# A change to a kernel

A Trainium2 kernel in raw Bass. Each change is traced through the code before it is run; then its result is given, and at the end why.

## The inputs

From the reference program:

~~~python
D_MODEL = 1024
BATCH = 1
SEQ = 512
DEPTH = 1
RET_HEADS = 4
RET_DK = 128
RET_DV = 256
RET_CHUNK = 128
ROPE_BASE = 10000.0
ATT_PATTERNS = ((128, 1), (512, 4), (2048, 16))
ATT_GROUPS = 3
ATT_HEADS_PER_GROUP = 4
ATT_HEADS = ATT_GROUPS * ATT_HEADS_PER_GROUP
ATT_DH = 128
ATT_QBLOCK = 128
REL_BUCKETS = 32
REL_MAX_EXACT = REL_BUCKETS // 2
REL_MAX_DIST = 2048
N_EXPERTS = 32
TOP_K = 4
D_EXPERT = D_MODEL
SWIGLU_LIMIT = 7.0
SWIGLU_ALPHA = 1.702
MOE_BLOCK = 128
EPS = 1e-6
GN_EPS = 1e-5
RET_QK_W = RET_HEADS * RET_DK
RET_V_W = RET_HEADS * RET_DV
ATT_W = ATT_HEADS * ATT_DH
ATT_OUT_W = ATT_HEADS_PER_GROUP * ATT_DH
IN_SPLITS = (RET_QK_W, RET_QK_W, RET_V_W, RET_V_W, ATT_W, ATT_W, ATT_W, D_MODEL, D_MODEL)
IN_W = 9728
MIX_WIDTH = D_MODEL
DA_HEADS = 4
DA_QK_DIM = 64
DA_V_DIM = 2 * DA_QK_DIM
DA_WIDTH = DA_HEADS * DA_V_DIM
GLA_HEADS = 4
GLA_V_DIM = 64
GLA_K_DIM = GLA_V_DIM // 2
GLA_WIDTH = GLA_HEADS * GLA_V_DIM
GLA_GATE_RANK = 16
GLA_GATE_NORM = 16.0
def setup_inputs(seed=0):
    out = dict(first_inputs(seed))
    for name, value in second_inputs(seed + 1).items():
        if name != "x":
            out[name + "_2"] = value
    for name, value in third_inputs(seed + 2).items():
        if name != "x":
            out[name + "_3"] = value
    return out
def setup_inputs(seed=0):
    import zlib
    import numpy as np
    out = dict(_drawn_inputs(seed))
    spreads = {}
    factors = {'b_mlp1': 5.074,
     'b_mlp2': 5.02,
     'rwkv_k_k_3': 6.966,
     'rwkv_ln_w_3': 8.0,
     'rwkv_ln_b_3': 8.0,
     'norm_final_3': 2.692}
    for name, (base, spread) in spreads.items():
        noise = np.random.default_rng([zlib.crc32(name.encode()), seed]).standard_normal(out[name].shape)
        drawn = base * np.exp(spread * noise) if base else spread * noise
        out[name] = jnp.asarray(drawn.astype(out[name].dtype))
    for name, factor in factors.items():
        out[name] = (out[name] * factor).astype(out[name].dtype)
    return out
~~~

## The kernel

This version passes the check below. Parts that the changes do not touch are left out, as marked.

~~~python
import math
from contextlib import ExitStack
import numpy as np
import concourse.bass as bass
from concourse import mybir
F32 = mybir.dt.float32
F32R = mybir.dt.float32r
I32 = mybir.dt.int32
ALU = mybir.AluOpType
ACT = mybir.ActivationFunctionType
AX = mybir.AxisListType.X
P = 128
# ... lines 13 to 15 left out
KD = D // P
# ... lines 17 to 35 left out
        first, _ = self.span.get(stage, (n, n))
# ... lines 37 to 40 left out
def columns(w, *spans):
    width = sum(n for _, n in spans)
    parts, at = [], 0
# ... lines 44 to 51 left out
class Kit:
    def __init__(self, nc, ctx, A, out, stream):
        self.nc, self.ctx, self.A, self.out, self.stream, self.scoped = nc, ctx, A, out, stream, []
# ... lines 55 to 59 left out
        self.ps = ctx.enter_context(nc.psum_tensor("psum", [P, 8, 512], F32))
        self.landed = [self.sem(f"slot{i}_landed") for i in range(RING)]
# ... lines 62 to 66 left out
        self.chunk_used = self.sem("chunk_used")
# ... lines 68 to 75 left out
    def sb(self, ctx, name, shape, dt=F32):
        return ctx.enter_context(self.nc.sbuf_tensor(name, shape, dt))
    def sem(self, name):
        sem = self.ctx.enter_context(self.nc.semaphore(name))
        self.scoped.append(sem)
        return sem
# ... lines 82 to 102 left out
    def dve_link(self, ins):
        self.dve_order_n += 1
        ins.then_inc(self.dve_order, 1)
        self.nc.vector.wait_ge(self.dve_order, self.dve_order_n)
    def slot(self, n, width=512):
        return self.ring[:, n % RING, :].rearrange("p (k n) -> p k n", n=width)
# ... lines 109 to 113 left out
    def refill(self, sp, first, last):
        for n in range(first, last):
            if n + RING < len(self.stream.chunks):
                sp.wait_ge(self.chunk_used, n + 1)
# ... lines 118 to 120 left out
    def use_T(self, pe, n, width, tile, src, out, last, m=P, sub=slice(None), nk=KD):
        w = self.slot(n, width)
# ... lines 123 to 125 left out
        if last:
            ins.then_inc(self.chunk_used, 1)
        return ins
def linear(K, stage, kind, src, per_unit, act=None, dve=None, act_runs_ahead=2):
    nc = K.nc
    first, last = K.stream.span[stage]
    units = (last - first) // per_unit
    assert units * per_unit == last - first
# ... lines 134 to 140 left out
    ahead = SplitAhead(K, last)
    with nc.Block() as block:
        @block.sync
        def _(sp):
            K.refill(sp, first, last)
        @block.gpsimd
        def _(po):
            ahead.low_ahead(po)
        @block.tensor
        def _(pe):
            for j in range(units):
# ... lines 152 to 155 left out
                total = sum(K.stream.chunks[first + j * per_unit + c][0][3].shape[1] for c in range(per_unit))
                for c in range(per_unit):
# ... lines 158 to 165 left out
                    w = K.slot(n, width)
                    for t in range(NT):
                        for k in range(nk):
                            ins = nc.tensor.matmul(out[:, t, 0:width], src[:, k0 + k, t * P:(t + 1) * P], w[:, k, :],
                                                   start=(k0 + k == 0), stop=(k0 + k == total - 1))
                    ins.then_inc(K.chunk_used, 1)
                    k0 += nk
        if act:
            @block.scalar
            def _(sc):
                for j in range(units):
                    sc.wait_ge(K.chunk_used, first + (j + 1) * per_unit)
# ... lines 178 to 185 stand in the diff
                for j in range(units):
                    if act:
                        ve.wait_ge(K.act_evac, act0 + j + 1)
                    ve.wait_ge(K.chunk_used, first + (j + 1) * per_unit)
                    dve(j, unit_banks(j)).then_inc(K.dve_evac, 1)
# ... lines 191 to 195 left out
class SplitAhead:
    def __init__(self, K, n):
        self.K, self.nc = K, K.nc
        self.next = n if n in K.split_no and n not in K.split_early else None
        if self.next is not None:
# ... lines 201 to 206 left out
    def wait_free(self, eng, n, place):
        if place == 0 and self.K.split_no[n]:
            eng.wait_ge(self.K.first_used, self.K.split_no[n])
        if place == 1 and self.K.split_no[n]:
            eng.wait_ge(self.K.chunk_used, n)
# ... lines 212 to 216 left out
    def make_high(self, sc, n, place):
        raw, high, _ = self.views(n, place)
        self.K.wait_chunk(sc, n)
        self.wait_free(sc, n, place)
        self.nc.scalar.activation(high, raw, ACT.Copy).then_inc(self.K.rounded, 1)
    def make_low(self, po, n, place):
# ... lines 223 to 235 stand in the diff
        self.begun = self.first in K.split_early
# ... lines 237 to 248 stand in the diff
        width = self.K.stream.chunks[n][0][0]
        return self.K.w[:, place, :, :].rearrange("p s (k n) -> p s k n", n=width)
    def used(self, ins, place):
        ins.then_inc(self.K.chunk_used if place else self.K.first_used, 1)
    def rows(self, out, x, w, r0, nr, opens, closes):
# ... lines 254 to 261 left out
        for r0, nr, place in self.halves[n]:
# ... lines 263 to 270 left out
def split_rows(K, name, src, pair):
    nc = K.nc
    rounded = K.sem(f"{name}_rounded")
    with nc.Block() as block:
        @block.scalar
        def _(sc):
            for k in range(0, KD, 2):
                nc.scalar.activation(pair[:, 0, k:k + 2, :], src[:, k:k + 2, :], ACT.Copy).then_inc(rounded, 1)
# ... lines 279 to 284 left out
def linear_split(K, stage, kind, src, per_unit, act=None, dve=None, act_runs_ahead=2, paired=True):
    nc = K.nc
    first, last = K.stream.span[stage]
    units = (last - first) // per_unit
    assert units * per_unit == last - first and (paired or kind == "N")
# ... lines 290 to 296 left out
    with ExitStack() as ctx:
        W = SplitWeights(K, stage)
# ... lines 299 to 306 left out
        total = at
        order = [(n, place) for n in range(first, last) for _, _, place in W.halves[n]]
        per = len(order) // units
        if not paired:
            parts = K.sb(ctx, f"{stage}_a", [P, 2, 2, 2, S], F32R)
            a_high, a_split = K.sem(f"{stage}_a_high"), K.sem(f"{stage}_a_split")
        def split_source(eng, i):
            n, place = order[i]
            r, nr = rows_of[n, place]
            high = parts[:, place, 0, 0:nr, :]
            if eng is nc.scalar:
                W.wait_free(eng, n, place)
                eng.activation(high, src[:, r:r + nr, :], ACT.Copy).then_inc(a_high, 1)
            else:
                eng.wait_ge(a_high, i + 1)
                eng.tensor_tensor(parts[:, place, 1, 0:nr, :], src[:, r:r + nr, :], high.bitcast(F32), ALU.subtract)\
                    .then_inc(a_split, 1)
        def take_units(eng, take):
            for j in range(units + 1):
                for i in range(per):
# ... lines 327 to 333 stand in the diff
                        take(j - 1)
        with nc.Block() as block:
            @block.sync
            def _(sp):
                K.refill(sp, first, last)
# ... lines 339 to 342 left out
            def _(pe):
                for j in range(units):
# ... lines 345 to 347 left out
                    for i in range(j * per, (j + 1) * per):
# ... lines 349 to 359 left out
                        else:
                            pe.wait_ge(a_split, i + 1)
                            x = parts[:, place, :, 0:nr, :]
                        for t in range(NT):
                            for k in range(nr):
                                for a, b in ((0, 0), (1, 0), (0, 1)):
                                    ins = nc.tensor.matmul(out[:, t, 0:width], x[:, a, k, t * P:(t + 1) * P],
                                                           w[:, b, k, :], start=(r + k + a + b == 0),
                                                           stop=(r + k == total - 1 and b == 1))
                        W.used(ins, place)
            @block.scalar
            def _(sc):
                def take(j):
                    sc.wait_ge(K.chunk_used, first + (j + 1) * per_unit)
                    if dve and j >= act_runs_ahead:
# ... lines 375 to 381 stand in the diff
                    def take(j):
                        if act:
                            ve.wait_ge(K.act_evac, act0 + j + 1)
                        ve.wait_ge(K.chunk_used, first + (j + 1) * per_unit)
                        dve(j, unit_banks(j)).then_inc(K.dve_evac, 1)
# ... lines 387 to 391 left out
def load_columns(K, name, vectors, ctx):
# ... lines 393 to 399 left out
    turned, copied = K.sem(f"{name}_turned"), K.sem(f"{name}_copied")
    with nc.sbuf_tensor(f"{name}_rows", [P, P], F32) as raw:
        with nc.Block() as block:
# ... lines 403 to 412 left out
            def _(ve):
                ve.wait_ge(turned, 1)
                nc.vector.tensor_copy(cols[:, :], K.ps[:, 0, 0:r]).then_inc(copied, 1)
    return cols, at
def modulation(K, stage, c_cols, bias, gates, scale1, shift1, scale2, shift2, g1, g2):
# ... lines 418 to 427 stand in the diff
        diag = K.sb(ctx, f"{stage}_diag", [P, 4, P])
        cols = K.sb(ctx, f"{stage}_cols", [P, 6, KD])
        with nc.Block() as block:
            @block.sync
            def _(sp):
                K.load(sp, brow[0:12, :], bias.rearrange("(s n) -> s n", n=512))
# ... lines 434 to 436 left out
                    sp.dma_start(K.x[:, :, :], K.x_source).then_inc(K.x_loaded, 16)
                K.refill(sp, first, last)
                if K.x_source is not None:
                    sp.wait_ge(K.x_loaded, 16)
                    K.x_source = None
# ... lines 442 to 449 stand in the diff
            @block.tensor
# ... lines 451 to 477 stand in the diff
                    K.dve_link(nc.vector.tensor_tensor(diag[:, :, :], out.rearrange("p (k q) -> p k q", q=P),
                                                       K.ident[:, :].unsqueeze(1).to_broadcast([P, 4, P]), ALU.mult))
                    K.dve_link(nc.vector.tensor_reduce(cols[:, sec, half * 4:half * 4 + 4], diag[:, :, :], AX,
                                                       ALU.add))
                    nc.vector.tensor_copy(sg[:, 0:1], cols[:, sec, 0:1]).then_inc(evac, 1)
                for scale, shift, g, sec in ((scale1, shift1, g1, 0), (scale2, shift2, g2, 3)):
                    K.dve_link(nc.vector.tensor_copy(shift, cols[:, sec, :]))
                    K.dve_link(nc.vector.scalar_tensor_tensor(scale, cols[:, sec + 1, :], 1.0, g, ALU.add, ALU.mult))
# ... lines 486 to 563 left out
def add_residual(K, stage, src, per_unit, gate=None):
    nc = K.nc
    def dve(j, banks):
        x = K.x[:, :, j * 512:(j + 1) * 512]
        if gate is not None:
            g = gate[:, j * 512:(j + 1) * 512].unsqueeze(1).to_broadcast([P, NT, 512])
            K.dve_link(nc.vector.tensor_tensor(banks, banks, g, ALU.mult))
        return nc.vector.tensor_tensor(x, banks, x, ALU.add)
    linear_split(K, stage, "N", src, per_unit, dve=dve, paired=False)
RH, RDK, RDV = 4, 128, 256
# ... lines 574 to 609 left out
def retention(K, pair, retT):
    nc, A = K.nc, K.A
    first, _ = K.stream.span["ret"]
# ... lines 613 to 616 left out
    with ExitStack() as ctx:
# ... lines 618 to 623 left out
        W = SplitWeights(K, "ret")
# ... lines 625 to 630 left out
        ps = K.ps
        with nc.Block() as block:
# ... lines 633 to 682 left out
            def _(sc):
                W.act_high(sc, first, 0)
                W.act_high(sc, first, 1)
                for h in range(RH):
                    W.act_high(sc, first + 3 * h + 1, 0)
                    W.act_high(sc, first + 3 * h + 1, 1)
                    sc.wait_ge(K.chunk_used, first + 3 * h + 1)
                    if h:
                        sc.wait_ge(rot_done, h)
                    nc.scalar.activation(raw[:, :, :], ps[:, 0:2, :], ACT.Copy).then_inc(raw_done, 1)
                    W.act_high(sc, first + 3 * h + 2, 0)
                    W.act_high(sc, first + 3 * h + 2, 1)
                    sc.wait_ge(K.chunk_used, first + 3 * h + 2)
                    if h:
                        sc.wait_ge(y_done, h)
                    nc.scalar.activation(v[:, :, :].rearrange("p t n -> p (t n)"),
                                         ps[:, 4:6, :].rearrange("p t n -> p (t n)"), ACT.Copy).then_inc(raw_done, 1)
                    sc.wait_ge(K.chunk_used, first + 3 * h + 3)
                    if h:
                        sc.wait_ge(ret_done, h)
                    nc.scalar.activation(sg[:, :, :].rearrange("p t n -> p (t n)"),
                                         ps[:, 6:8, :].rearrange("p t n -> p (t n)"), ACT.Sigmoid).then_inc(g_done, 1)
                    if h < RH - 1:
# ... lines 706 to 713 stand in the diff
                    nc.scalar.activation(retT[:, 2 * h:2 * h + 2, :], ps[:, 0:2, :], ACT.Copy).then_inc(out_done, 1)
            @block.vector
            def _(ve):
                ve.wait_ge(K.loads, K.loads_n)
                for h in range(RH):
                    ve.wait_ge(raw_done, 2 * h + 1)
                    K.dve_link(nc.vector.tensor_tensor(t1[:, :, :], raw[:, :, :],
                                                       cos[:, :].unsqueeze(1).to_broadcast([P, 2, S]), ALU.mult))
# ... lines 722 to 724 left out
                    K.dve_link(nc.vector.tensor_tensor(qk[:, :, :], ps[:, 2:4, :],
                                                       sin[:, :].unsqueeze(1).to_broadcast([P, 2, S]), ALU.mult))
# ... lines 727 to 754 left out
def sigmoid_gate(K, stage, pair, dst):
    linear_split(K, stage, "T", pair, 1,
           act=lambda j, banks: K.nc.scalar.activation(dst[:, 2 * j:2 * j + 2, :], banks, ACT.Sigmoid))
def bias_tables(K, name, rel, hot_dram, jobs, heads):
    nc = K.nc
    row_done, ready, copied = K.sem(f"{name}_row"), K.sem(f"{name}_ready"), K.sem(f"{name}_copied")
    written, loads0 = [K.sem(f"{name}_written{i}") for i in range(2)], K.loads_n
    scratch = nc.dram_tensor(f"{name}_rows", (len(jobs), P * 1024), F32, kind="Internal").ap()
    with ExitStack() as ctx:
        rb = K.sb(ctx, f"{name}_rel", [33, heads])
        rbb = K.sb(ctx, f"{name}_relb", [33, heads, P])
        hot = K.sb(ctx, f"{name}_hot", [33, hot_dram.shape[1]])
        row = K.sb(ctx, f"{name}_rowb", [P, 2, 1024])
        with nc.Block() as block:
            @block.sync
            def _(sp):
                K.load(sp, rb[0:32, :], rel)
                K.load(sp, hot[:, :], hot_dram)
                for i, (_, _, w, _, _, _) in enumerate(jobs):
                    sp.wait_ge(copied, i + 1)
# ... lines 775 to 784 left out
            def _(ve):
# ... lines 786 to 788 left out
                nc.vector.tensor_copy(rbb[:, :, :], rb[:, :].unsqueeze(2).to_broadcast([33, heads, P]))\
                    .then_inc(ready, 1)
                for i, (_, _, w, _, _, _) in enumerate(jobs):
# ... lines 792 to 795 left out
                    nc.vector.tensor_copy(row[:, i % 2, 0:w],
                                          K.ps[:, b:b + 2, :].rearrange("p a n -> p (a n)")[:, 0:w]).then_inc(copied, 1)
            @block.tensor
            def _(pe):
                pe.wait_ge(ready, 2)
                for i, (head, q0, w, _, _, _) in enumerate(jobs):
                    if i >= 4:
                        pe.wait_ge(copied, i - 3)
# ... lines 804 to 808 left out
def dilated(K, pair, attT, T0, T12):
    nc = K.nc
    first, _ = K.stream.span["att"]
    names = "proj scores softmax transposed pT av norm oT copied summed maxed".split()
    proj, scores, softmax, transposed, p_ready, av, norm, o_turned, copied, biased, maxed = (
        K.sem(f"att_{n}") for n in names)
    scale = float(P) ** -0.5
    ps = K.ps
    with ExitStack() as ctx:
        qk = K.hT[:, 0:6, :]
        W = SplitWeights(K, "att")
# ... lines 820 to 825 left out
        with nc.Block() as block:
# ... lines 827 to 830 left out
            def _(pe):
# ... lines 832 to 840 left out
                def turn_output(u):
                    pe.wait_ge(norm, u + 1)
                    if u:
                        pe.wait_ge(copied, u)
                    nc.tensor.transpose(ps[:, 7, 0:P], o[:, :], K.ident[:, :]).then_inc(o_turned, 1)
                for h in range(AH):
                    n = first + 5 * h
                    if h:
                        pe.wait_ge(copied, 4 * h)
# ... lines 850 to 889 left out
            def _(sc):
# ... lines 891 to 893 left out
                def take_output(u):
                    sc.wait_ge(o_turned, u + 1)
                    nc.scalar.activation(attT[:, u // 4, u % 4::4], ps[:, 7, 0:P], ACT.Copy).then_inc(copied, 1)
                highs(first)
                for h in range(AH):
                    n = first + 5 * h
                    for g in range(AG):
                        highs(n + g + 1)
                        sc.wait_ge(K.chunk_used, n + g + 1)
                        if h:
                            sc.wait_ge(scores, 4 * h)
                        nc.scalar.activation(qk[:, 2 * g:2 * g + 2, :], ps[:, 2 * g:2 * g + 2, :], ACT.Copy)\
                            .then_inc(proj, 1)
                    highs(n + 4)
                    sc.wait_ge(K.chunk_used, n + 4)
                    nc.scalar.activation(v[:, 1:3, :, :],
                                         ps[:, 6:8, :].rearrange("p a (b g n) -> p g (a b) n", g=2, n=P), ACT.Copy)\
                        .then_inc(proj, 1)
                    sc.wait_ge(K.chunk_used, n + 5)
                    nc.scalar.activation(v[:, 0, :, :].rearrange("p b c -> p (b c)"), ps[:, 0, :], ACT.Copy)\
                        .then_inc(proj, 1)
# ... lines 915 to 922 stand in the diff
                        nc.scalar.activation(s[:, u % 2, :], s[:, u % 2, :], ACT.Exp, bias=nm[:, u % 2:u % 2 + 1],
                                             scale=1.0, accum_out=l[:, u % 2:u % 2 + 1]).then_inc(softmax, 1)
                        sc.wait_ge(transposed, u + 1)
                        if u:
                            sc.wait_ge(av, u)
                        nc.scalar.activation(pT[:, :], ps[:, 4:6, :].rearrange("p a n -> p (a n)")[:, 0:6 * P],
                                             ACT.Copy).then_inc(p_ready, 1)
# ... lines 930 to 1095 left out
class Experts:
    def __init__(self, K, bufs):
        self.K, self.nc, self.B = K, K.nc, bufs
# ... lines 1099 to 1110 left out
        self.first = K.stream.span["moe"][0]
# ... lines 1112 to 1115 left out
    def act_high(self, sc, u, j):
# ... lines 1117 to 1119 left out
        self.nc.scalar.activation(self.B["high"][:, j % HALVES, :], self.raw(j), ACT.Copy).then_inc(self.high, 1)
    def act_first_high(self, sc, j):
        self.K.wait_chunk(sc, self.first + j // 2)
        self.nc.scalar.activation(self.B["high"][:, j, :], self.raw(j), ACT.Copy).then_inc(self.high, 1)
# ... lines 1124 to 1135 left out
    def dve_pick(self, ve, v, first=False):
# ... lines 1137 to 1146 left out
    def dve_stage(self, ve, v, first=False):
# ... lines 1148 to 1172 left out
    def dve_unit(self, ve, u, ahead=True):
# ... lines 1174 to 1232 left out
    def pool_gather(self, po, v, first=False):
# ... lines 1234 to 1257 left out
    def pool_unit(self, po, u, ahead=True):
# ... lines 1259 to 1263 left out
    def act_xe(self, sc, v):
        sc.wait_ge(self.x_turned, v + 1)
        self.nc.scalar.activation(self.B["xe"][:, 0, :, :].rearrange("p k n -> p (k n)"),
                                  self.K.ps[:, 4:6, :].rearrange("p a n -> p (a n)"), ACT.Copy).then_inc(self.xe_high, 1)
    def act_unit(self, sc, u, ahead=True):
# ... lines 1269 to 1276 left out
        def turned(c):
            sc.wait_ge(self.a_turned, u * 4 + (c + 5))
            nc.scalar.activation(B["aT"][:, 0, 2 * c:2 * c + 2, :].rearrange("p a b -> p (a b)"),
                                 self.K.ps[:, 3, 0:256], ACT.Copy).then_inc(self.aT_high, 1)
# ... lines 1281 to 1296 left out
    def pe_place(self, pe, v, first=False):
# ... lines 1298 to 1312 left out
    def pe_unit(self, pe, u, ahead=True):
        nc, ps, B = self.nc, self.K.ps, self.B
# ... lines 1315 to 1356 left out
def mixture(K, posm, gate, gsplit, units, rows, gates_f):
    nc, A, ring = K.nc, K.A, K.stream
    first, last = ring.span["moe"]
# ... lines 1360 to 1362 left out
    loads0, after = K.loads_n, SplitAhead(K, last)
    with ExitStack() as ctx:
        sb = lambda name, shape, dt=F32: K.sb(ctx, f"moe_{name}", shape, dt)
# ... lines 1366 to 1386 left out
        with nc.Block() as block:
            @block.sync
            def _(sp):
# ... lines 1390 to 1414 left out
                for n in range(last, min(last + RING, len(ring.chunks))):
                    X.wait_low(sp, n1, 2 * (n - last + RING) + 1)
# ... lines 1417 to 1421 left out
            def _(ve):
                n1 = ve.value_load(unit_last[0:1, 0:1], min_val=EXPERTS - 1, max_val=EXPERTS + SPILLS - 1)
                ve.wait_ge(K.loads, loads0 + 96)
                nc.vector.tensor_copy(B["gcol"][:, :, 0:2], slots[:, 1:3].unsqueeze(1).to_broadcast([P, NT, 2]))
# ... lines 1426 to 1455 left out
                X.dve_unit(ve, n1, ahead=False)
            @block.gpsimd
            def _(po):
# ... lines 1459 to 1466 left out
                X.pool_unit(po, n1, ahead=False)
                after.low_ahead(po)
            @block.scalar
            def _(sc):
# ... lines 1471 to 1474 left out
                    K.wait_chunk(sc, first + chunk)
                    sc.nop().then_inc(X.landed[X.ring_slot(chunk)], 16)
                sc.wait_ge(K.loads, loads0 + 96)
                nc.scalar.activation(B["b1"][:, :], b1raw, ACT.Copy).then_inc(b1_high, 1)
                X.act_xe(sc, 0)
# ... lines 1480 to 1487 stand in the diff
                pe.nop().then_inc(X.a_turned, 4)
                pe.nop().then_inc(K.chunk_used, RING)
                for t in range(NT):
                    ins = nc.tensor.transpose(K.ps[0:EXPERTS, 3, t * P:(t + 1) * P], gate[:, t, 0:EXPERTS],
                                              K.ident[:, :])
# ... lines 1493 to 1509 left out
                X.pe_unit(pe, n1, ahead=False)
# ... lines 1511 to 1562 left out
        final_norm(K, "b1_out", A["g_final"], False)
def attention_out(K, attT, merge):
    nc = K.nc
    first, last = K.stream.span["att_o"]
    ahead = SplitAhead(K, last)
# ... lines 1568 to 1575 stand in the diff
        @block.sync
        def _(sp):
            K.refill(sp, first, last)
        @block.tensor
        def _(pe):
            for j in range(2):
                K.wait_chunk(pe, first + j)
                w = K.slot(first + j)
# ... lines 1584 to 1587 left out
                ins.then_inc(K.chunk_used, 1)
        @block.vector
        def _(ve):
            for j in range(2):
                ve.wait_ge(K.chunk_used, first + j + 1)
# ... lines 1593 to 1619 left out
def group_norm(K, name, view, groups, width, eps, centre=False):
    nc = K.nc
    var, root = K.sem(f"{name}_var"), K.sem(f"{name}_root")
    with ExitStack() as ctx:
# ... lines 1624 to 1626 left out
        spread = ms[:, :].unsqueeze(2).to_broadcast([P, groups, width])
# ... lines 1628 to 1644 left out
def turn_tiles(K, name, sources, dests, scale=None):
    nc = K.nc
    turned, copied = K.sem(f"{name}_turned"), K.sem(f"{name}_copied")
    with nc.Block() as block:
        @block.tensor
        def _(pe):
            for i, src in enumerate(sources):
                if i >= 8:
                    pe.wait_ge(copied, i - 7)
# ... lines 1654 to 1657 left out
        def _(sc):
            for i, dst in enumerate(dests):
                sc.wait_ge(turned, i + 1)
                s = scale(i) if scale else None
                nc.scalar.activation(dst, K.ps[:, i % 8, :], ACT.Identity, scale=s if s is not None else 1.0, bias=0.0)\
                    .then_inc(copied, 1)
def diff_attention(K, name, qT, kT, v, TB, neg_lam, a_out):
    nc, ps = K.nc, K.ps
# ... lines 1666 to 1668 left out
    with ExitStack() as ctx:
# ... lines 1670 to 1674 left out
        with nc.Block() as block:
# ... lines 1676 to 1706 left out
            def _(sc):
                for u in range(U):
# ... lines 1709 to 1717 left out
                    nc.scalar.activation(pT[:, 0:n], ps[:, 4, 0:n], ACT.Copy).then_inc(pT_ready, 1)
# ... lines 1719 to 1748 left out
def gla(K, glrT, gqk, gv, gr, b_out):
    nc, ps, A = K.nc, K.ps, K.A
# ... lines 1751 to 1754 left out
    W = GH * GDK
    with ExitStack() as ctx:
# ... lines 1757 to 1773 left out
        with nc.Block() as block:
# ... lines 1775 to 1827 left out
            def _(sc):
# ... lines 1829 to 1840 left out
                nc.scalar.activation(kT[:, :], ps[:, 5, :], ACT.Copy).then_inc(qkT_ready, 1)
            @block.vector
            def _(ve):
# ... lines 1844 to 1861 left out
                for h in range(GH):
                    ve.wait_ge(scored, h + 1)
                    nc.vector.tensor_tensor(at[:, :, h, :], ps[:, 4 + h, :].rearrange("p (t n) -> p t n", n=P),
                                            tri[:, 0, :].unsqueeze(1).to_broadcast([P, NT, P]), ALU.mult)\
# ... lines 1866 to 1882 left out
        with nc.Block() as block:
# ... lines 1884 to 1891 left out
            def _(ve):
                ve.wait_ge(K.loads, K.loads_n)
                o = b_out[:, :, :].rearrange("p t (h d) -> p (t h) d", d=GDV)
                K.dve_link(nc.vector.tensor_tensor(o, o, gn[:, :].unsqueeze(1).to_broadcast([P, NT * GH, GDV]), ALU.mult))
# ... lines 1896 to 1899 left out
def pooling(K, u, scale_cols, mixedT):
    nc, ps, A = K.nc, K.ps, K.A
    pooled, copied, mixed = K.sem("pool_pooled"), K.sem("pool_copied"), K.sem("pool_mixed")
    with ExitStack() as ctx:
# ... lines 1904 to 1906 left out
        with nc.Block() as block:
# ... lines 1908 to 1913 left out
            def _(pe):
# ... lines 1915 to 1925 left out
                pe.wait_ge(copied, 1)
# ... lines 1927 to 1932 left out
            def _(ve):
                ve.wait_ge(pooled, 1)
                nc.vector.tensor_copy(pT[:, :, :], ps[:, 0:2, :]).then_inc(copied, 1)
# ... lines 1936 to 1938 left out
def swiglu_up(K, stage, pair, ffT):
    nc = K.nc
    with nc.sbuf_tensor(f"{stage}_sig", [P, 2, 2, S], F32) as sg:
# ... lines 1942 to 1946 left out
        linear_split(K, stage, "T", pair, 2, act=act, dve=dve)
def block2(K):
    nc, A = K.nc, K.A
    with ExitStack() as ctx:
# ... lines 1951 to 1954 left out
        with ExitStack() as mix:
# ... lines 1956 to 1961 left out
            with nc.sbuf_tensor("b2_xpair", [P, 2, KD, S], F32R) as pair:
                split_rows(K, "b2_xpair", K.hT, pair)
                linear_split(K, "b2_qkv", "N", pair, 2,
                             act=lambda j, b: nc.scalar.activation(dests[j], b, ACT.Copy))
                linear_split(K, "b2_rest", "N", pair, 1,
                             act=lambda j, b: nc.scalar.activation(rest[:, j, :, :], b[:, :, 0:256], ACT.Copy))
            first, last = K.stream.span["b2_lr"]
            ahead = SplitAhead(K, last)
# ... lines 1970 to 1977 stand in the diff
                @block.sync
                def _(sp):
                    K.refill(sp, first, last)
                @block.tensor
                def _(pe):
# ... lines 1983 to 1985 left out
                def _(ve):
                    ve.wait_ge(K.chunk_used, first + 1)
# ... lines 1988 to 2030 left out
            with nc.sbuf_tensor("b2_sg", [P, DV], F32) as sg:
                with nc.Block() as block:
# ... lines 2033 to 2036 left out
                    def _(ve):
# ... lines 2038 to 2040 left out
                        K.dve_link(nc.vector.tensor_tensor(o, o, sg[:, :].unsqueeze(1).to_broadcast([P, NT * DH, DV]),
# ... lines 2042 to 2057 left out
HD = 64
# ... lines 2059 to 2083 left out
def forget_sums(K, fcols, neg_f):
    nc, ps, A = K.nc, K.ps, K.A
    absd, expd, lnd, spread, summed = (K.sem(f"ff_{n}") for n in "abs exp ln spread sum".split())
    with ExitStack() as ctx:
# ... lines 2088 to 2091 left out
        with nc.Block() as block:
# ... lines 2093 to 2097 left out
            def _(ve):
# ... lines 2099 to 2106 left out
                nc.vector.tensor_copy(lfb[:, :, :, :].rearrange("p t h n -> p (t h) n"),
                                      fcols[:, :, :].rearrange("p t h -> p (t h)").unsqueeze(2)
                                      .to_broadcast([P, NT * 4, P])).then_inc(spread, 1)
                ve.wait_ge(summed, 1)
# ... lines 2111 to 2118 left out
            def _(pe):
# ... lines 2120 to 2125 left out
                ins.then_inc(summed, 1)
def causal_attention(K, qkT, v, neg_f, y):
    nc, ps, A = K.nc, K.ps, K.A
# ... lines 2129 to 2131 left out
    with ExitStack() as ctx:
# ... lines 2133 to 2137 left out
        with nc.Block() as block:
# ... lines 2139 to 2176 left out
            def _(sc):
                for u in range(U):
# ... lines 2179 to 2186 left out
                    nc.scalar.activation(pT[:, :, 0:n], ps[:, 4:6, 0:n], ACT.Copy).then_inc(pT_ready, 1)
            @block.vector
            def _(ve):
                def soften(u):
# ... lines 2191 to 2204 left out
                    nc.vector.tensor_tensor(s[:, b, :, i * P:n], s[:, b, :, i * P:n],
                                            mask[:, :].unsqueeze(1).to_broadcast([P, 2, P]), ALU.add).then_inc(diag, 1)
# ... lines 2207 to 2242 left out
def rwkv_prepare(K, feat, col, alpha, beta, decay_end, sgT, vtok, bonus):
    nc, ps, A = K.nc, K.ps, K.A
# ... lines 2245 to 2250 left out
    with ExitStack() as ctx:
# ... lines 2252 to 2260 left out
        with nc.Block() as block:
# ... lines 2262 to 2299 left out
            def _(sc):
# ... lines 2301 to 2303 left out
                nc.scalar.activation(vtok, ps[:, 0:4, :], ACT.Copy).then_inc(vc, 1)
# ... lines 2305 to 2352 left out
def rwkv_scan(K, rho, alpha, beta, kappa, decay_end, vtok, y, spare):
    nc, ps, A = K.nc, K.ps, K.A
# ... lines 2355 to 2362 left out
    with ExitStack() as ctx:
# ... lines 2364 to 2371 left out
        T, TT, X = by_head(K.hT[:, 4:6, :]), by_head(K.hT[:, 6:8, :]), by_head(spare)
# ... lines 2373 to 2385 left out
        with nc.Block() as block:
# ... lines 2387 to 2492 left out
            def _(sc):
                for t in range(NT):
                    sc.wait_ge(tr, t + 1)
                    nc.scalar.activation(tok[:, :, :], ps[:, 0:3, :], ACT.Copy).then_inc(tok_ready, 1)
# ... lines 2497 to 2506 left out
            def _(ve):
                ve.wait_ge(K.loads, loads0 + 32)
                nc.vector.memset(st[:, 0, :, :], 0.0).then_inc(s_ready, 1)
                for t in range(NT):
# ... lines 2511 to 2536 left out
                    for l in range(L):
                        for m in range(2):
                            hs = slice(4 * m, 4 * m + 4)
                            half = lambda bank: ps[:, bank, :].rearrange("p (c n) -> p c n", n=P)
# ... lines 2541 to 2563 left out
                    for cc in range(CT):
                        nc.vector.tensor_tensor(G[:, cc, :, :], id2[:, :].unsqueeze(1).to_broadcast([P, RW_T, HD]),
                                                gh[:, cc, 0, :, :], ALU.subtract)
                        ins = nc.vector.tensor_tensor(Hn[:, cc, :, :], gh[:, cc, 1, :, :],
                                                      W[:, :, cc:cc + 1].to_broadcast([P, RW_T, HD]), ALU.mult)
                    K.dve_link(ins)
                    nc.vector.tensor_copy(st[:, CT, 0, 0:1], st[:, 0, 0, 0:1]).then_inc(gh_ready, 1)
                    for cc in range(CT):
                        n = t * CT + cc
                        ve.wait_ge(ch, n + 1)
                        K.dve_link(nc.vector.tensor_tensor(st[:, cc + 1, :, :],
                                                           ps[:, cc % 2, 0:256].rearrange("p (c d) -> p c d", d=HD),
                                                           W[:, :, cc:cc + 1].to_broadcast([P, RW_T, HD]), ALU.mult))
# ... lines 2577 to 2587 left out
def rwkv_finish(K, y, sgT, vtok, bonus):
    nc, ps, A = K.nc, K.ps, K.A
    group_norm(K, "rw_gn", y[:, :, :].rearrange("p t (h d) -> p (t h) d", d=HD), NT * RW_H, HD, GN_EPS_3, centre=True)
    gated = K.sem("rf_gate")
    with ExitStack() as ctx:
        g2 = K.sb(ctx, "rf_g2", [P, 512])
        lw = K.sb(ctx, "rf_lw", [P, 2, 512])
        with nc.Block() as block:
# ... lines 2596 to 2607 left out
            def _(ve):
                ve.wait_ge(K.loads, K.loads_n)
                for i, op in enumerate((ALU.mult, ALU.add)):
                    K.dve_link(nc.vector.tensor_tensor(y[:, :, :], y[:, :, :],
                                                       lw[:, i, :].unsqueeze(1).to_broadcast([P, NT, 512]), op))
                heads = lambda a: a[:, :, :].rearrange("p t (h d) -> p (t h) d", d=HD)
                K.dve_link(nc.vector.tensor_tensor(heads(vtok), heads(vtok),
                                                   bonus[:, :].unsqueeze(2).to_broadcast([P, NT * RW_H, HD]), ALU.mult))
# ... lines 2616 to 2618 left out
def conv_up(K, stage, pair, cw, ffT):
    nc = K.nc
    first, last = K.stream.span[stage]
    units = FFN_T // 2
    copied, conv, sig, made = (K.sem(f"cu_{n}") for n in "copied conv sig made".split())
    with ExitStack() as ctx:
        u = K.sb(ctx, "cu_u", [P, 2, 4, S + 2])
        c, sg = K.hT[:, 0:4, :], K.hT[:, 4:6, :]
        W = SplitWeights(K, stage)
# ... lines 2628 to 2631 left out
        with nc.Block() as block:
            @block.sync
            def _(sp):
                K.refill(sp, first, last)
            @block.tensor
            def _(pe):
                for j in range(units):
                    if j >= 2:
                        pe.wait_ge(copied, j - 1)
# ... lines 2641 to 2647 left out
            def _(sc):
                for j in range(units + 1):
                    for i in range(4):
                        if j < units:
                            W.act_high(sc, first + 2 * j + i // 2, i % 2)
                        if j and i == 1:
                            sc.wait_ge(K.chunk_used, first + 2 * j)
                            if j >= 3:
                                sc.wait_ge(conv, j - 2)
                            nc.scalar.activation(u[:, (j - 1) % 2, :, 2:],
                                                 K.ps[:, 4 * ((j - 1) % 2):4 * ((j - 1) % 2) + 4, :], ACT.Copy)\
                                .then_inc(copied, 1)
                        if j and i == 3:
                            sc.wait_ge(conv, j)
                            if j > 1:
# ... lines 2663 to 2670 stand in the diff
                for j in range(units):
                    ve.wait_ge(copied, j + 1)
                    tiles = (2 * j, 2 * j + 1, FFN_T + 2 * j, FFN_T + 2 * j + 1)
                    for tap in (2, 1, 0):
                        for i, n in enumerate(tiles):
# ... lines 2676 to 2691 left out
def block3(K):
    nc, A = K.nc, K.A
    with ExitStack() as ctx:
# ... lines 2695 to 2705 left out
        with ExitStack() as mix:
            ya = K.sb(mix, "b3_ya", [P, NT, 512])
            with ExitStack() as att:
# ... lines 2709 to 2712 left out
                with nc.sbuf_tensor("b3_xpair", [P, 2, KD, S], F32R) as pair:
                    split_rows(K, "b3_xpair", K.hT, pair)
                    linear_split(K, "b3_qk", "T", pair, 1,
                                 act=lambda j, b: nc.scalar.activation(qkT[:, 2 * j:2 * j + 2, :], b, ACT.Copy))
                    linear_split(K, "b3_v", "N", pair, 1,
                                 act=lambda j, b: nc.scalar.activation(v[:, j, :, :], b[:, :, 0:256], ACT.Copy))
                linear(K, "b3_f", "N", K.hT, 1,
                       act=lambda j, b: nc.scalar.activation(f[:, :, :], b[:, :, 0:4], ACT.Copy))
# ... lines 2721 to 2767 left out
def shape_constants():
    c = {"k_ident": np.eye(P, dtype=np.float32)}
    half = RDK // 2
    inv = np.float32(10000.0) ** (-np.arange(half, dtype=np.float32) / np.float32(half))
# ... lines 2772 to 2775 left out
    rot[np.arange(half) + half, np.arange(half)] = -1.0
    rot[np.arange(half), np.arange(half) + half] = 1.0
# ... lines 2778 to 2794 left out
    tok, slot = np.arange(S).reshape(NT, P).T, np.arange(P)
# ... lines 2796 to 2808 left out
        before = ((f + P - p) < win) / np.float32(win)
# ... lines 2810 to 2833 left out
        K = Kit(nc, ctx, A, out, stream)
# ... lines 2835 to 2869 left out
~~~

## The check

Each version is built for the chip and then run in the instruction-level simulator with its race detector on. The run must end, and the outputs must be finite and agree with the reference within bounds. A version can fail by a data race, a semaphore race, a deadlock, NaN or inf, wrong values, a read of memory that it has not written, or a refusal by the build. The simulator fills memory that was never written with NaN and refuses most reads of bytes that still belong to an earlier tile.

## Change 1, to the kernel above

~~~diff
--- before.py
+++ after.py
@@ -178,8 +178,7 @@
                     if dve and j >= act_runs_ahead:
                         sc.wait_ge(K.dve_evac, dve0 + j - act_runs_ahead + 1)
                     act(j, unit_banks(j)).then_inc(K.act_evac, 1)
-                for place in range(2):
-                    ahead.high_ahead(sc, place)
+                ahead.high_ahead(sc)
         if dve:
             @block.vector
             def _(ve):
@@ -223,13 +222,12 @@
         raw, high, low = self.views(n, place)
         po.wait_ge(self.K.rounded, self.number(n, place))
         self.nc.gpsimd.tensor_tensor(low, raw, high.bitcast(F32), ALU.subtract).then_inc(self.K.split, 1)
-    def high_ahead(self, sc, place):
+    def high_ahead(self, sc):
         if self.next is not None:
-            self.make_high(sc, self.next, place)
+            self.make_high(sc, self.next, 0)
     def low_ahead(self, po):
         if self.next is not None:
-            for place in range(2):
-                self.make_low(po, self.next, place)
+            self.make_low(po, self.next, 0)
 class SplitWeights(SplitAhead):
     def __init__(self, K, stage):
         self.first, self.last = K.stream.span[stage]
@@ -237,12 +235,13 @@
         super().__init__(K, self.last)
         self.halves = {n: self.halves_of(n) for n in range(self.first, self.last)}
     def act_high(self, sc, n, place):
-        if n > self.first or not self.begun:
+        if n > self.first or place or not self.begun:
             self.make_high(sc, n, place)
     def pool(self, po):
-        for n in range(self.first + self.begun, self.last):
+        for n in range(self.first, self.last):
             for place in range(2):
-                self.make_low(po, n, place)
+                if n > self.first or place or not self.begun:
+                    self.make_low(po, n, place)
         self.low_ahead(po)
     def ready(self, pe, n, place):
         pe.wait_ge(self.K.split, self.number(n, place))
@@ -327,7 +326,7 @@
                     if j < units and eng is nc.scalar:
                         W.act_high(nc.scalar, *order[j * per + i])
                     if j == units and i == 0 and eng is nc.scalar:
-                        W.high_ahead(nc.scalar, 0)
+                        W.high_ahead(nc.scalar)
                     if j < units and not paired:
                         split_source(eng, j * per + i)
                     if i == 1 and j and take:
@@ -375,7 +374,6 @@
                         sc.wait_ge(K.dve_evac, dve0 + j - act_runs_ahead + 1)
                     act(j, unit_banks(j)).then_inc(K.act_evac, 1)
                 take_units(nc.scalar, take if act else None)
-                W.high_ahead(sc, 1)
             if dve or not paired:
                 @block.vector
                 def _(ve):
@@ -418,10 +416,13 @@
     nc = K.nc
     first, last = K.stream.span[stage]
     sig_done, cs_done, evac = K.sem(f"{stage}_sig"), K.sem(f"{stage}_cs"), K.sem(f"{stage}_evac")
+    copied, summed = K.sem(f"{stage}_copied"), K.sem(f"{stage}_summed")
     ahead = SplitAhead(K, last)
     with ExitStack() as ctx:
         sg = K.sb(ctx, f"{stage}_sg", [P, KD])
-        cs = K.sb(ctx, f"{stage}_c", [P, KD, P])
+        cs = K.sb(ctx, f"{stage}_c", [P, KD, 32])
+        parts = K.sb(ctx, f"{stage}_parts", [P, 2, 512])
+        heads = K.sb(ctx, f"{stage}_heads", [P, P])
         cv = K.sb(ctx, f"{stage}_cv", [P, KD])
         brow = K.sb(ctx, f"{stage}_b", [P, 512])
         sel = K.sb(ctx, f"{stage}_sel", [P, 12, P])
@@ -442,8 +443,12 @@
             @block.scalar
             def _(sc):
                 nc.scalar.activation(sg[:, :], c_cols, ACT.Sigmoid).then_inc(sig_done, 1)
-                for place in range(2):
-                    ahead.high_ahead(sc, place)
+                for s in range(12):
+                    sc.wait_ge(K.chunk_used, first + 2 * s + 2)
+                    if s >= 2:
+                        sc.wait_ge(summed, s - 1)
+                    nc.scalar.activation(parts[:, s % 2, :], K.ps[:, s % 2, :], ACT.Copy).then_inc(copied, 1)
+                ahead.high_ahead(sc)
             @block.gpsimd
             def _(po):
                 ahead.low_ahead(po)
@@ -451,27 +456,38 @@
             def _(pe):
                 pe.wait_ge(cs_done, 1)
                 pe.wait_ge(K.loads, K.loads_n)
+                def total(s):
+                    if s >= 4:
+                        pe.wait_ge(evac, s - 3)
+                    out = K.ps[:, 4 + s % 4, :]
+                    nc.tensor.matmul(out, sel[0:12, s, :], brow[0:12, :], start=True, stop=False)
+                    pe.wait_ge(copied, s + 1)
+                    nc.tensor.matmul(out, heads[:, :], parts[:, s % 2, :], start=False, stop=True).then_inc(summed, 1)
                 for s in range(12):
-                    if s >= 8:
-                        pe.wait_ge(evac, s - 7)
-                    out = K.ps[:, s % 8, :]
-                    nc.tensor.matmul(out, sel[0:12, s, :], brow[0:12, :], start=True, stop=False)
+                    if s >= 2:
+                        pe.wait_ge(copied, s - 1)
                     for c in range(2):
                         n = first + 2 * s + c
                         K.wait_chunk(pe, n)
                         for k in range(4):
-                            ins = nc.tensor.matmul(out, cs[:, 4 * c + k, :], K.slot(n)[:, k, :], start=False,
-                                                   stop=(c == 1 and k == 3))
+                            ins = nc.tensor.matmul(K.ps[32 * k:32 * k + 32, s % 2, :], cs[:, 4 * c + k, :],
+                                                   K.slot(n)[:, k, :], start=(c == 0), stop=(c == 1))
                         ins.then_inc(K.chunk_used, 1)
+                    if s:
+                        total(s - 1)
+                total(11)
             @block.vector
             def _(ve):
                 ve.wait_ge(sig_done, 1)
                 K.dve_link(nc.vector.tensor_tensor(cv[:, :], sg[:, :], c_cols, ALU.mult))
                 nc.vector.tensor_copy(sel[:, :, :], K.ident[:, 0:12].unsqueeze(2).to_broadcast([P, 12, P]))
-                nc.vector.tensor_copy(cs[:, :, :], cv[:, :].unsqueeze(2).to_broadcast([P, KD, P])).then_inc(cs_done, 1)
+                K.dve_link(nc.vector.memset(heads[:, :], 0.0))
+                for g in range(4):
+                    nc.vector.memset(heads[32 * g:32 * g + 1, :], 1.0)
+                nc.vector.tensor_copy(cs[:, :, :], cv[:, :].unsqueeze(2).to_broadcast([P, KD, 32])).then_inc(cs_done, 1)
                 for s in range(12):
-                    ve.wait_ge(K.chunk_used, first + 2 * s + 2)
-                    out, sec, half = K.ps[:, s % 8, :], s // 2, s % 2
+                    ve.wait_ge(summed, s + 1)
+                    out, sec, half = K.ps[:, 4 + s % 4, :], s // 2, s % 2
                     if sec in (2, 5):
                         nc.vector.tensor_copy(gates[:, sec // 3, half * 512:(half + 1) * 512], out).then_inc(evac, 1)
                         continue
@@ -706,8 +722,7 @@
                         W.act_high(sc, first + 3 * h + 3, 0)
                         W.act_high(sc, first + 3 * h + 3, 1)
                     else:
-                        W.high_ahead(sc, 0)
-                        W.high_ahead(sc, 1)
+                        W.high_ahead(sc)
                     sc.wait_ge(var_done, h + 1)
                     nc.scalar.activation(sd[:, :], mv[:, :, 1], ACT.Sqrt).then_inc(sd_done, 1)
                     sc.wait_ge(tr_done, h + 1)
@@ -915,8 +930,7 @@
                     if h < AH - 1:
                         highs(n + 5)
                     else:
-                        W.high_ahead(sc, 0)
-                        W.high_ahead(sc, 1)
+                        W.high_ahead(sc)
                     for c in range(4):
                         u = 4 * h + c
                         sc.wait_ge(maxed, u + 1)
@@ -1480,8 +1494,7 @@
                 with sc.Fori(0, n1) as u:
                     X.act_unit(sc, u)
                 X.act_unit(sc, n1, ahead=False)
-                for place in range(2):
-                    after.high_ahead(sc, place)
+                after.high_ahead(sc)
             @block.tensor
             def _(pe):
                 n1 = pe.value_load(unit_last[0:1, 0:1], min_val=EXPERTS - 1, max_val=EXPERTS + SPILLS - 1)
@@ -1568,8 +1581,7 @@
     with nc.Block() as block:
         @block.scalar
         def _(sc):
-            for place in range(2):
-                ahead.high_ahead(sc, place)
+            ahead.high_ahead(sc)
         @block.gpsimd
         def _(po):
             ahead.low_ahead(po)
@@ -1970,8 +1982,7 @@
             with nc.Block() as block:
                 @block.scalar
                 def _(sc):
-                    for place in range(2):
-                        ahead.high_ahead(sc, place)
+                    ahead.high_ahead(sc)
                 @block.gpsimd
                 def _(po):
                     ahead.low_ahead(po)
@@ -2663,8 +2674,7 @@
                                 sc.wait_ge(made, j - 1)
                             nc.scalar.activation(sg, c[:, 0:2, :], ACT.Sigmoid).then_inc(sig, 1)
                     if j == units:
-                        W.high_ahead(sc, 0)
-                        W.high_ahead(sc, 1)
+                        W.high_ahead(sc)
             @block.vector
             def _(ve):
                 steps = 0
~~~

### Trace

1. The hunks, in order.
- `linear`: the ACT tail calls `ahead.high_ahead(sc)` once instead of once per place.
- `SplitAhead`: `high_ahead` and `low_ahead` prepare place 0 of the next chunk only.
- `SplitWeights`: `act_high` and `pool` now prepare place 1 of the first chunk inside the stage (`rounded`, `split`, `K.w[:, 1]`).
- `linear_split`: one call at `j == units and i == 0`; the trailing `W.high_ahead(sc, 1)` goes.
- `modulation` setup: semaphores `copied`, `summed`; `cs` shrinks to [P, 8, 32]; new `parts` [P, 2, 512] and `heads` [P, P].
- `modulation` ACT: copies banks 0/1 to `parts`.
- `modulation` PE: four column tiles into banks 0/1, then `total` into banks 4..7.
- `modulation` DVE: fills `heads`, waits on `summed`, reads banks 4..7.
- `retention`, `dilated`, `mixture`, `attention_out`, `b2_lr`, `conv_up`: one call of the new form.

2. Is each half still made exactly once? With `begun` true, the previous stage makes (first, 0). In the new stage `if n > self.first or place or not self.begun` is false for (first, 0), true for (first, 1) and every later pair. `pool` uses the same test from `range(self.first, self.last)`. With `begun` false all pairs are made. No half is lost or doubled, on ACT or on Pool.

3. Do the counts of `rounded` and `split` still mean the same halves? `make_low` waits `rounded >= number(n, place)`. The increment order stays (first, 0), (first, 1), (first+1, 0), and so on; only the block in which (first, 1) is made moves. `number` is left out, but nothing in the order it counts has changed. That closes the wait in `ready` too.

4. Do all consumers request (first, 1) before PE needs it? `retention` prints `W.act_high(sc, first, 0)` and `W.act_high(sc, first, 1)` at its head. `conv_up` asks `first + 2 * j + i // 2, i % 2`: at j=0 this is (first, 0), (first, 1), (first+1, 0), (first+1, 1). `linear_split` calls `W.act_high(nc.scalar, *order[j * per + i])` with `order` listing both places. `dilated` calls `highs(first)` first; its body is left out, though the non-begun case already requires it to cover both halves.

5. Can the moved half deadlock? For place 1, `wait_free` waits `chunk_used >= n` with n the first chunk of the stage. All chunks 0..n-1 were consumed by earlier stages, so that wait is met at the start without any matmul of this stage. For place 0 the `first_used` wait is unchanged. In the unpaired branch, ACT at i=0 skips the weight half, runs `split_source`, then at i=1 makes (first, 1); none of this waits on PE's use of (first, 1). It closes.

6. Are paired ACT and Pool tails consistent? Each printed `low_ahead` has one `high_ahead`: in `linear`, `modulation`, `mixture`, `attention_out`, `b2_lr`, and through `pool` in the split stages. Pool expects one half and ACT supplies one. In `modulation` the ACT call now follows twelve copies, so Pool merely waits longer; those copies do not wait on Pool.

7. `modulation` PE arithmetic. Formerly each of 128 rows of `out` held eight k-products plus bias. Now quadrant k holds, in 32 equal rows, chunks c=0 and c=1 of that k: `cs[:, 4 * c + k, :]` is [128, 32], the moving operand [128, 512], the output partitions 32k..32k+31. `heads` has ones on rows 0, 32, 64, 96 and zeros elsewhere, so `heads.T @ parts` puts the sum of the four rows on every partition. `sel` adds bias row s. The value equals the old one, apart from summation order.

8. Are the four start flags safe in one bank? For c=0 every k uses `start=True`. The Trainium skill's PSUM page makes the zero region the bank times the quadrants written, and calls groups in different quadrants independent. So k=1's start leaves quadrant 0's bits, and the c=1 matmuls add in each quadrant. `total` has its own bank: bias `start=True`, then `heads` with `start=False`, covering the same 512 columns and 128 partitions.

9. Is the operand form legal? Output starts are 0, 32, 64, 96; the TensorE page allows exactly these as column tiles, with the output's start partition selecting the tile. M=32 fits one tile. Both SBUF operands start at partition 0 and span K=128, so all four use the same row tile; the warning about different row tiles sharing a bank does not apply. Declared dtypes of `cs`, `parts` and `heads` are F32; the old `cs` was F32 against the same slots. The builder's own inference for start 96 is not printed.

10. The loop by hand. s=0: PE writes bank 0, `chunk_used` reaches first+2. ACT copies to `parts[0]`, `copied`=1. s=1: PE writes bank 1, then `total(0)` waits `copied >= 1`, writes bank 4, `summed`=1. s=2: PE waits `copied >= 1`, which frees bank 0; ACT for s=2 waits `summed >= 1`, which means `parts[0]` was read by `total(0)`. `total(1)` waits `copied >= 2`, bank 5. Middle, s=6: PE waits `copied >= 5`, so bank 0's s=4 copy is finished; `total(5)` waits `evac >= 2`, freeing bank 5 from s=1. Last: s=11 waits `copied >= 10`; ACT waits `summed >= 10`, given by `total(9)`, issued in trip 10. `total(10)` needs `copied >= 11` and `evac >= 7`; `total(11)` needs `copied >= 12` and `evac >= 8`. No wait points forward.

11. Could ACT read a bank before all four tiles land? `chunk_used` rides on k=3 of c=1. The TensorE page states that MATMULs finish in program order, also when packed in tiles, so k=0..2 are complete. Banks in use at once: ACT on s%2, PE on the other or on 4..7, DVE on a bank freed through `evac`. Before `total(s)` reuses a bank, the evacuation at s-4 has incremented: directly for gates, and for others by the copy to `sg` following linked reads. No bank collision remains.

12. DVE setup. `K.dve_link(nc.vector.memset(heads[:, :], 0.0))` waits for completion before the four one-row memsets overwrite, so the overlapping writes are ordered. Their starts 0, 32, 64, 96 are on quadrants. Is `heads` visible to PE? `cs_done` is on the later copy. The PSUM page calls the VectorE queue strict FIFO, and the VectorE page says the next op, unless it is not held, starts only when the pipe drains, with a warning about visibility between adjacent ops. The four one-row writes precede a full copy of 256 elements carrying the semaphore. That completion follows them, and PE first reads `heads` in `total(0)`, after sixteen tile matmuls and an ACT copy.

13. Initialisation and space. All 128 rows of `parts` come from quadrants written by the four tiles, so zeros in `heads` never meet unwritten bytes. Per partition: `cs` 4096 to 1024 B, `parts` +4096, `heads` +512, net +1536 B. The full total cannot be formed. Two more semaphores per call cannot be counted against the limit, since `Kit`'s scoping lines are left out.

14. Weighing. No certain fault is found. The riskiest new access is ACT's read of all four quadrants of bank s%2; it closes with `ins.then_inc(self.K.chunk_used, 1)`'s counterpart in `modulation`, `ins.then_inc(K.chunk_used, 1)` on the last tile, with matmuls completing in order. Residual risks are a build rule on start partition 96 and the one-row memsets signalled through a later instruction. The forecast is a pass.

Verdict before the run: it passes the check (chance of passing: 82 in 100).

### Result

The version passed the check.

## Why change 1 passed

A near version failed with a data race:

~~~text
RaceCondition: Single-core race (core 0)
WRITE(mod1_heads) without proper synchronization with prior op WRITE(mod1_heads) which is DVE instruction #5, but this WRITE is only synchronized with DVE instructions through #3.
Prior Instruction I-387 : DVE Memset out=[dt.float32@mod1_heads_set:[[128, 128], [1, 128]]] mode=Const constant=0 
Current Instruction I-388 : DVE Memset out=[dt.float32@mod1_heads_set:[[128, 1], [1, 128]]] mode=Const constant=1065353216 
~~~

From that version to this one:

~~~diff
--- before.py
+++ after.py
@@ -482,5 +482,5 @@
                 K.dve_link(nc.vector.tensor_tensor(cv[:, :], sg[:, :], c_cols, ALU.mult))
                 nc.vector.tensor_copy(sel[:, :, :], K.ident[:, 0:12].unsqueeze(2).to_broadcast([P, 12, P]))
-                nc.vector.memset(heads[:, :], 0.0)
+                K.dve_link(nc.vector.memset(heads[:, :], 0.0))
                 for g in range(4):
                     nc.vector.memset(heads[32 * g:32 * g + 1, :], 1.0)
~~~

The new `heads` tile is most easily broken. It is zeroed whole and then four of its rows are overwritten with ones, all on VectorE.

The near version had a bare `nc.vector.memset(heads[:, :], 0.0)`. The message names exactly this pair. The prior write is the constant-0 memset of [128, 128], DVE instruction #5. The current write is the one-row constant-1 memset, "only synchronized with DVE instructions through #3". Queue order alone did not count as an ordering between two overlapping writes. That rule comes from the message.

In this version `K.dve_link(nc.vector.memset(heads[:, :], 0.0))` increments `dve_order` on the zero fill and makes VectorE wait for it. The four one-row writes therefore start after it has completed, and they touch rows 0, 32, 64 and 96, so they do not overlap one another.

The other new orderings also hold. `parts[:, s % 2, :]` is rewritten only after `sc.wait_ge(summed, s - 1)`. Banks 0 and 1 are reused only after `pe.wait_ge(copied, s - 1)`, and banks 4 to 7 after `pe.wait_ge(evac, s - 3)`. The four `start=(c == 0)` matmuls write different quadrants, whose groups the Trainium skill's PSUM page calls independent.

On a chip. No chip run of this version is shown, and a pass in the simulator leaves that open.

The trace in hindsight. The forecast was right. Step 12 decided it: it quotes the linked zero fill and says why the overlapping one-row writes are ordered, which is the very pair the near version raced on. Steps 8, 10 and 11 close the accumulation, the semaphore counts and the bank reuse; their numbers recount correctly. Step 14 quotes `ins.then_inc(self.K.chunk_used, 1)`, which no printed line reads; the line it rests on, `ins.then_inc(K.chunk_used, 1)`, is printed in `modulation`.

Step 14 ranks ACT's read of banks 0 and 1 as the riskiest access, although the near version's message shows the `heads` writes were the place that broke there. The result settles the open doubts for the build and the simulator: output start 96, the space total, the added semaphores, and `heads` signalled through the later `cs` copy. Steps 3, 4 and 13 leaned on left-out lines: `number`, the body of `highs`, and the semaphore scoping.

To carry over. When a new constant tile is filled whole and then partly overwritten on VectorE, check that a completion wait stands between the fill and the overlapping write, because the race detector did not accept queue order there.
